# A change to a kernel

A Trainium2 kernel in Tile. Each change is traced through the code before it is run; then its result is given, and at the end why.

## The inputs

From the reference program:

~~~python
D_MODEL = 1024
BATCH = 1
SEQ = 128
DEPTH = 1
DEC_BATCH = 1
DEC_SEQ = 1024
PAST_LEN = 128
GRID_W = 64
MLA_HEADS = 8
Q_LORA = 384
KV_LORA = 256
QK_NOPE = 64
QK_ROPE = 32
V_DIM = 64
QK_SCALE = (QK_NOPE + QK_ROPE) ** -0.5
QBLK = 128
ROPE_BASE = 10000.0
HG_HEADS = 8
HG_DK = 64
HG_DV = 64
CHUNK = 16
D_FF = 2816
EPS = 1e-6
N_MOD = 9
MLA_W = MLA_HEADS * V_DIM
HG_KW = HG_HEADS * HG_DK
HG_W = HG_HEADS * HG_DV
IN_SPLITS = (Q_LORA, KV_LORA, QK_ROPE, HG_KW, HG_KW, HG_KW, HG_W, HG_W, D_MODEL, D_MODEL)
D_IN = Q_LORA + KV_LORA + QK_ROPE + 3 * HG_KW + 2 * HG_W + 2 * D_MODEL
kernel_name = "hybrid_mla_hgrn2_prefix_dit_step"
_drawn_inputs = setup_inputs
def setup_inputs(seed: int = 0) -> dict:
    key = jax.random.key(seed)
    ks = list(jax.random.split(key, 32))
    D = D_MODEL
    def nrm(shape, s=1.0):
        return s * jax.random.normal(ks.pop(), shape, jnp.float32)
    def gain(shape):
        return 1.0 + nrm(shape, 0.1)
    return {
        "x_prompt": nrm((BATCH, SEQ, D)),
        "x_sample": nrm((DEC_BATCH, DEC_SEQ, D)),
        "cache_ckv": nrm((DEC_BATCH, DEPTH, PAST_LEN, KV_LORA)),
        "cache_krope": nrm((DEC_BATCH, DEPTH, PAST_LEN, QK_ROPE)),
        "state_hgrn": nrm((DEC_BATCH, DEPTH, 2, HG_HEADS, HG_DK, HG_DV), 0.5),
        "c": nrm((DEC_BATCH, D)),
        "c_ctx": nrm((D,)),
        "w_ada": nrm((DEPTH, D, N_MOD * D), 0.5 * D ** -0.5),
        "b_ada": nrm((DEPTH, N_MOD * D), 0.01),
        "norm_g": gain((DEPTH, 3, D)),
        "ffn1_w1": nrm((DEPTH, D, D_FF), D ** -0.5),
        "ffn1_w3": nrm((DEPTH, D, D_FF), D ** -0.5),
        "ffn1_w2": nrm((DEPTH, D_FF, D), D_FF ** -0.5),
        "ffn2_w1": nrm((DEPTH, D, D_FF), D ** -0.5),
        "ffn2_w3": nrm((DEPTH, D, D_FF), D ** -0.5),
        "ffn2_w2": nrm((DEPTH, D_FF, D), D_FF ** -0.5),
        "w_in": nrm((DEPTH, D, D_IN), D ** -0.5),
        "q_norm_g": gain((DEPTH, Q_LORA)),
        "w_qb": nrm((DEPTH, Q_LORA, MLA_HEADS * (QK_NOPE + QK_ROPE)), Q_LORA ** -0.5),
        "kv_norm_g": gain((DEPTH, KV_LORA)),
        "w_kvb": nrm((DEPTH, KV_LORA, MLA_HEADS * (QK_NOPE + V_DIM)), KV_LORA ** -0.5),
        "w_up_attn": nrm((DEPTH, MLA_W, D), MLA_W ** -0.5),
        "hg_gamma": nrm((2, DEPTH + 1, HG_KW), 0.5),
        "hg_norm_g": gain((DEPTH, HG_DV)),
        "w_up_rec": nrm((DEPTH, HG_W, D), HG_W ** -0.5),
        "w_out": nrm((DEPTH, D, D), D ** -0.5),
        "final_g": gain((D,)),
    }
def setup_inputs(seed=0):
    import zlib
    import numpy as np
    out = dict(_drawn_inputs(seed))
    spreads = {}
    factors = {'cache_ckv': 8.0,
     'cache_krope': 8.0,
     'state_hgrn': 8.0,
     'b_ada': 2.716,
     'q_norm_g': 8.0,
     'w_qb': 2.747,
     'hg_norm_g': 5.551}
    for name, (base, spread) in spreads.items():
        noise = np.random.default_rng([zlib.crc32(name.encode()), seed]).standard_normal(out[name].shape)
        drawn = base * np.exp(spread * noise) if base else spread * noise
        out[name] = __import__('jax').numpy.asarray(drawn.astype(out[name].dtype))
    for name, factor in factors.items():
        out[name] = (out[name] * factor).astype(out[name].dtype)
    return out
~~~

## The kernel

This version passes the check below. Parts that the changes do not touch are left out, as marked.

~~~python
from contextlib import ExitStack
from functools import partial
from itertools import chain
import concourse.bass as bass
import concourse.tile as tile
from concourse import mybir
from concourse.bass import ts
F32 = mybir.dt.float32
F32R = mybir.dt.float32r
BF16 = mybir.dt.bfloat16
U8 = mybir.dt.uint8
AF = mybir.ActivationFunctionType
ALU = mybir.AluOpType
AX = mybir.AxisListType
PSUM = bass.MemoryType.PSUM
DRAM = bass.MemoryType.DRAM
P = 128
D = 1024
KT = D // P
TL = 1024
TC = 128
T = TL + TC
TW = T + 8
CW = 384
NCH = T // CW
FF = 2816
NF = FF // P
ORDER = (2, 0, 1)
FINAL = (768, 1152), (0, 512), (512, 768)
G = 32
H = 8
# ... lines 32 to 35 left out
QW = T // 4
QUARTERS = [(q * QW, (q + 1) * QW) for q in range(4)]
QS = 3, 0, 1, 2
QORDER = [QUARTERS[q] for q in QS]
PAIRS = (3, 0), (1, 2)
PLAIN = 4, 3
PRODUCTS = (1, 6, 7, 5, 2, 4, 3)
GROUPS = (3, 2), (7, 3), (13, 3)
# ... lines 44 to 47 left out
    lo, hi = span(c)
# ... lines 49 to 72 left out
class Trunk:
    def __init__(self, tc, a, o):
        self.tc, self.nc, self.a, self.o = tc, tc.nc, a, o
    def run(self):
        self.part, self.mode, self.chunks, self.bg = {}, "ffn1", ORDER, iter(())
        nc, tc, a = self.nc, self.tc, self.a
        with ExitStack() as st:
            self.cp = st.enter_context(tc.tile_pool(name="cp", bufs=1))
            self.wp = st.enter_context(tc.tile_pool(name="wp", bufs=1))
            self.tp = st.enter_context(tc.tile_pool(name="tp", bufs=27))
            self.dp = st.enter_context(tc.tile_pool(name="dp", bufs=1, space=DRAM))
            self.consts()
            self.xs = self.dp.tile([KT, P, T], F32, name="xs")
            self.modt = self.cp.tile([P, 9, KT, 2], F32, name="modt")
            self.gs = self.cp.tile([P, 3, KT, 2], F32, name="gs")
            with ExitStack() as s1:
                self.ffn_pools(s1)
                self.start()
                self.ffn_fast(0, 2, 1)
            self.mode = "mix"
            self.mixer()
            with ExitStack() as s1:
                self.mode = "ffn2"
                self.ffn_pools(s1)
# ... lines 97 to 148 stand in the diff
        return self.tp.tile([P, TW], dt, tag="T", name=name)
    def consts(self):
        nc, cp, a = self.nc, self.cp, self.a
        self.cc = cp.tile([P, KT, 2], F32, name="cc")
        nc.sync.dma_start(self.cc, a["cc"])
        self.vec = cp.tile([P, 126], F32, name="vec")
        nc.sync.dma_start(self.vec, a["vecs"])
        self.ident = cp.tile([P, P], F32, name="ident")
        nc.sync.dma_start(self.ident, a["ident"])
        self.ones = cp.tile([P, P], F32, name="ones")
        nc.vector.memset(self.ones, 1.0 / D)
        self.epst = cp.tile([P, 1], F32, name="epst")
        nc.vector.memset(self.epst, EPS)
        self.bada = self.vec[:, 0:72].rearrange("p (m k) -> p m k", m=9)
        self.ng = self.vec[:, 72:96].rearrange("p (m k) -> p m k", m=3)
# ... lines 164 to 183 left out
    def ffn_pools(self, st):
        tc = self.tc
        self.st = "st", 1
        self.nt, self.hfb = (("hf", 3), 3) if self.mode == "ffn1" else (("sl", 4), 3)
        self.fp = st.enter_context(tc.tile_pool(name="fp", bufs=1, reuse_waits="tile"))
        self.pp = st.enter_context(tc.tile_pool(name="pp", bufs=1, space=PSUM, reuse_waits="tile"))
    def hl(self, raw, shape, eng=None, pin=lambda i: i, home=None):
        if home == "half":
            wh, wl = [[self.half(n, F32R)[:, : D // 2] for _ in range(2)] for n in ("wxh", "wxl")]
            for v in range(2):
                src = raw[:, 0, ts(v, D // 2)]
                self.nc.scalar.copy(wh[v], src)
                self.nc.gpsimd.tensor_sub(wl[v], src, wh[v])
            return wh, wl
        if home == "pieces":
            wh, wl = [self.wp.tile(shape, F32R, tag=t, bufs=3, name=t) for t in ("wh", "wl")]
            for v in range(2):
                k = slice(4 * v, 4 * v + 4)
                self.nc.scalar.copy(wh[:, k], raw[:, k])
                self.nc.vector.tensor_sub(wl[:, k], raw[:, k], wh[:, k])
            return wh, wl
        if home == "low":
            wh, wl = [self.wp.tile(shape, F32R, tag=t, bufs=3, name=t) for t in ("wh", "wl")]
            self.nc.scalar.copy(wh, raw)
            n = shape[1] // 2
            for v in range(2):
                k = ts(v, n)
                self.nc.vector.tensor_sub(wl[:, k], raw[:, k], wh[:, k])
            return wh, wl
        if home:
            wh, wl = [home(n)[:, :D].rearrange("p (o d) -> p o d", o=1) for n in ("wxh", "wxl")]
        else:
            wh = self.wp.tile(shape, F32R, tag="wh", bufs=3, name="wh")
            wl = self.wp.tile(shape, F32R, tag="wl", bufs=3, name="wl")
        pin(self.nc.scalar.copy(wh, raw))
        pin((eng or self.nc.gpsimd).tensor_sub(wl, raw, wh))
        return wh, wl
    def load_w(self, src, kt, m, pin=lambda i: i, home=None):
# ... lines 222 to 258 stand in the diff
        acc = small("adac")[:, : 32 * len(ms)].rearrange("p (m h k s) -> p m h k s", m=len(ms), h=2, k=KT)
        junk = small("junk").bitcast(BF16)[:, :HD]
        w2 = w2("wada")
        ws = [w2[:, :HD], w2[:, HD : 2 * HD]]
        units = [(h, i, k) for h in range(2) for i in range(len(ms)) for k in range(KT)]
        def load(n):
            h, i, k = units[n]
            nc.sync.dma_start(ws[n % 2], a["w_aT"][ms[i] - 2, k, :, ts(h, HD)])
        cs = None
        for n, (h, i, k) in enumerate(units):
            if not i and not k:
                cs = [cb() if cb else self.half("cb")[:, :HD] for _ in range(2)]
                row = [self.half("row")[:, :HD] for _ in range(2)] if cb else cs
                for s in range(2):
                    nc.sync.dma_start(row[s], a["cr"][s : s + 1, ts(h, HD)].to_broadcast([P, HD]))
                if not n:
                    load(0)
# ... lines 276 to 287 left out
            if h and k == KT - 1:
                nc.vector.tensor_add(acc[:, i, 0], acc[:, i, 0], acc[:, i, 1])
                b = self.bada[:, ms[i]].unsqueeze(2).to_broadcast([P, KT, 2])
                nc.vector.tensor_tensor(self.modt[:, ms[i]], acc[:, i, 0], b, ALU.add)
                self.ada_end(ms[i])
            yield
    def ada_end(self, m):
        nc = self.nc
        if m in (2, 8):
            nc.vector.tensor_scalar(self.modt[:, m], self.modt[:, m], 0.5, None, ALU.mult)
        if m % 3 == 1:
            nc.vector.scalar_tensor_tensor(
                self.gs[:, m // 3],
                self.modt[:, m],
                1.0,
                self.ng[:, m // 3].unsqueeze(2).to_broadcast([P, KT, 2]),
                ALU.add,
                ALU.mult,
            )
# ... lines 307 to 318 stand in the diff
        nc = self.nc
        n = QW if self.mode == "ffn2" else CW
        if w > n:
            t = self.half("rt")[:, :w]
        else:
            t = self.fp.tile([P, n], F32, tag="hf", bufs=self.hfb, name="rt")[:, :w]
        nc.scalar.activation(r, ps, AF.Ln, bias=self.epst)
        nc.scalar.activation(r, r, AF.Exp, scale=-0.5)
        nc.vector.scalar_tensor_tensor(t, ps, EPS, r, ALU.add, ALU.mult)
        nc.vector.scalar_tensor_tensor(t, t, -0.5, r, ALU.mult, ALU.mult)
        nc.vector.scalar_tensor_tensor(r if out is None else out, t, 1.5, r, ALU.add, ALU.mult)
    def stat(self, c, k):
        nc = self.nc
        lo, hi = span(c)
        cs, n = slice(lo, hi), hi - lo
        sq = self.fp.tile([P, n], F32, tag="hf", bufs=self.hfb, name="sq")
        nc.scalar.activation(sq, self.x[k][:, cs], AF.Square)
        if k == 0:
            self.part[c] = self.bank("up", "acc", n)
            nc.vector.tensor_copy(self.part[c], sq)
        else:
            acc = self.part[c]
            nc.vector.tensor_add(self.rs[:, cs] if k == KT - 1 else acc, acc, sq)
    def norm(self, c, i):
        nc = self.nc
        lo, hi = span(c)
        cs = slice(lo, hi)
        rs = self.rs[:, cs]
        if self.mode != "mix":
            rs = self.bank("ps1", "rsp", hi - lo)
        last = self.mode == "mix"
# ... lines 350 to 355 left out
        for k in range(KT):
            t = self.fp.tile([P, hi - lo], F32, tag=self.nt[0], bufs=self.nt[1], name="xn")
            if last:
                for a, b, s in segs(c):
                    v, th, tl = t[:, a - lo : b - lo], self.xh[k][:, a:b], self.xl[k][:, a:b]
                    g, sh = self.gs[:, i, k, s : s + 1], self.modt[:, 3 * i, k, s : s + 1]
# ... lines 362 to 364 left out
                    nc.vector.scalar_tensor_tensor(tl, v, sh, th, ALU.add, ALU.subtract)
                yield
                continue
            nc.vector.tensor_mul(t, self.x[k][:, cs], rs)
            for a, b, s in segs(c):
                v = t[:, a - lo : b - lo]
                g, sh = self.gs[:, i, k, s : s + 1], self.modt[:, 3 * i, k, s : s + 1]
                nc.scalar.activation(v, v, AF.Identity, scale=g, bias=sh)
            if i == 2:
                q, r, j = self.place(c)
                nc.sync.dma_start(self.hd[r, k % 4][:, 2 * (k // 4) + j], t)
                th, tl = [v[:, k % 4] for v in self.B[q][k // 4]]
            else:
                th, tl = self.xh[k][:, cs], self.xl[k][:, cs]
            nc.scalar.copy(th, t)
            nc.gpsimd.tensor_sub(tl, t, th)
            yield
    def place(self, c):
# ... lines 383 to 404 stand in the diff
        lo, hi = span(c)
        ps = self.pp.tile([P, hi - lo], F32, tag=self.st[0], bufs=self.st[1], name="nps")
        rs = self.rs[:, lo:hi]
        self.nc.tensor.matmul(ps, self.ones, rs, start=True, stop=True)
        self.rstd(rs, ps, hi - lo, out)
    def split(self, q, k, pin):
        nc = self.nc
        for lo, hi, s in segs(QUARTERS[q]):
            g = self.gs[:, 0, k, s : s + 1]
            xv = self.x[k][:, lo:hi]
            hv, lv = [t[:, k % 4, lo - q * QW : hi - q * QW] for t in self.B[q][k // 4]]
            pin(nc.scalar.activation(hv, xv, AF.Identity, scale=g))
            pin(nc.vector.scalar_tensor_tensor(lv, xv, g, hv, ALU.mult, ALU.subtract))
    def mm3(self, ps, terms, start=True, stop=True, pin=lambda i: i):
        nc = self.nc
        n = len(terms)
        for i, (wh, wl, xh, xl) in enumerate(terms):
            pin(nc.tensor.matmul(ps, wh, xh, start=start and i == 0, stop=False))
            pin(nc.tensor.matmul(ps, wh, xl, start=False, stop=False))
            pin(nc.tensor.matmul(ps, wl, xh, start=False, stop=stop and i == n - 1))
    def dense(self, w, c, tag, bufs, m=P):
# ... lines 426 to 431 left out
    def dense_g(self, w, c, tag, bufs, m=P):
        wh, wl = w
        ps = self.pp.tile([m, CW], F32, tag=tag, bufs=bufs, name=tag)
        cs = slice(c * CW, (c + 1) * CW)
# ... lines 436 to 440 left out
    def down(self, ws, hs, gm, c, m, tag="dn", bufs=3):
        nc = self.nc
        lo, hi = span(c)
        cs = slice(lo, hi)
        ps = self.pp.tile([P, hi - lo], F32, tag=tag, bufs=bufs, name=tag)
# ... lines 446 to 455 left out
    def down_group(self, w2, fs, hs, gm, ws=None):
        ws = ws or [self.load_w(w2[f], 1, D) for f in fs]
# ... lines 458 to 463 left out
    def down_last(self, w2, fs, hs, gm, nxt, early={}):
# ... lines 465 to 468 left out
        ws = [early.get(i) or self.load_w(w2[fs[i]], 1, D, home=spare if i == 3 else None) for i in o]
# ... lines 470 to 491 left out
    def down_final(self, ws, hs, gm):
        nc, pin = self.nc, self.tc.keep_in_program_order
        self.lnexp()
        fin = iter(())
        for lo, hi in FINAL:
            n, first, last = hi - lo, (lo, hi) == FINAL[0], (lo, hi) == FINAL[-1]
            steps = (0, 0, 1, 0, 1, 2, 2, 0) if last else (0, 0, 1, 1, 2, 2, 2, 2)
            acc = self.rs[:, lo:hi]
            pend, stat, early = [], None, {}
# ... lines 501 to 503 left out
            if first:
                for m in range(3):
                    early[m] = self.pp.tile([P, n], F32, tag="dn", bufs=3, name="dn")
                    self.mm3(early[m], terms(m)[:3], stop=False, pin=pin)
            for m in range(KT):
# ... lines 509 to 512 left out
                    ps = self.pp.tile([P, n], F32, tag="dn", bufs=3, name="dn")
# ... lines 514 to 517 left out
                for a, b, s in ((lo, min(hi, TL), 0), (max(lo, TL), hi, 1)):
                    if a < b:
                        xv = self.x[m][:, a:b]
                        g = self.modt[:, gm, m, s : s + 1]
                        pin(nc.vector.scalar_tensor_tensor(xv, ps[:, a - lo : b - lo], g, xv, ALU.mult, ALU.add))
                xv = self.x[m][:, lo:hi]
                sq = self.half("sq")[:, :n] if m else acc
                pin(nc.scalar.activation(sq, xv, AF.Square))
                if last and m > 3:
                    pend.append(sq)
                    if m == 4:
                        stat = self.pp.tile([P, n], F32, tag="up", bufs=3, name="nps")
# ... lines 530 to 549 left out
    def final(self, lo, hi, pin, ps=None):
# ... lines 551 to 553 left out
            ps = self.pp.tile([P, n], F32, tag="st", bufs=1, name="nps")
            pin(nc.tensor.matmul(ps, self.ones, r, start=True, stop=True))
        pin(nc.scalar.activation(r, ps, AF.Ln, bias=self.epst))
        pin(nc.scalar.activation(r, r, AF.Exp, scale=-0.5))
# ... lines 558 to 569 left out
        nc, a, cp = self.nc, self.a, self.cp
# ... lines 571 to 582 left out
    def mixer(self):
# ... lines 584 to 590 left out
        with ExitStack() as st:
            self.fp = st.enter_context(tc.tile_pool(name="hp", bufs=1, reuse_waits="tile"))
            self.pp = st.enter_context(tc.tile_pool(name="pp", bufs=1, space=PSUM, reuse_waits="tile"))
            self.st, self.nt, self.hfb = ("sm", 3), ("t", 3), 2
            self.hgrn()
        with ExitStack() as st:
            self.kp = self.fp = st.enter_context(tc.tile_pool(name="kp", bufs=1, reuse_waits="tile"))
            self.pp = st.enter_context(tc.tile_pool(name="pp", bufs=1, space=PSUM, reuse_waits="tile"))
# ... lines 599 to 640 left out
        pt = self.pp.tile([P, CW], F32, tag="sm", bufs=3, name="vt")
# ... lines 642 to 657 left out
        sq = self.tt(F32, "osq")[:, :T]
        nc.scalar.activation(sq, oT[:, :T], AF.Square)
        held, normed = [], []
# ... lines 661 to 687 left out
    def hgrn(self):
        nc, pin = self.nc, self.tc.keep_in_program_order
# ... lines 690 to 693 left out
        A, B = slice(0, 64), slice(64, P)
# ... lines 695 to 726 left out
        for i, _ in enumerate(weave(feed(0))):
# ... lines 728 to 739 left out
        for _ in pre:
# ... lines 741 to 774 left out
        for i, _ in enumerate(work):
# ... lines 776 to 779 left out
        for n, _ in enumerate(self.proj_gate(19, 3, pairs[3])):
# ... lines 781 to 784 left out
        raw = self.wp.tile([P, KT, P], F32, tag="raw", bufs=2, name="raw")
# ... lines 786 to 796 left out
    def tmp(self, n, bufs=1, sh=(P, CW)):
        return self.fp.tile(list(sh), F32, tag=n, bufs=bufs, name=n)
    def scan_pre(self, d, b):
        nc = self.nc
        fs, q, QP, hh = d["f"], d["pair"]["q"], d["QP"], d["h"] % 2
        A, B = slice(0, 64), slice(64, P)
        c0 = b * CW
        X, Y = self.XY
# ... lines 805 to 844 left out
    def scan_lev(self, d, b):
        nc = self.nc
        QP, hh, Gall = d["QP"], d["h"] % 2, d["Gall"]
        A, B = slice(0, 64), slice(64, P)
# ... lines 849 to 875 left out
        for dst, mi, (_, ps) in zip((A1, A2), (0, 1), pair):
# ... lines 877 to 917 left out
        pt = self.pp.tile([P, 3, P], F32, tag="sm", bufs=3, name="kt")
# ... lines 919 to 931 left out
    def scan_out(self, d):
        nc = self.nc
        h, V, QP, Gall, S, dS = d["h"], d["pair"]["V"], d["QP"], d["Gall"], d["S"], d["dS"]
        A, B = slice(0, 64), slice(64, P)
# ... lines 936 to 959 left out
        cs = slice(c * CW, (c + 1) * CW)
        ps = self.pp.tile([P, CW], F32, tag="sm", bufs=3, name="ops")
# ... lines 962 to 964 left out
    def attn(self):
# ... lines 966 to 975 left out
        with tc.tile_pool(name="np", bufs=1, reuse_waits="tile") as self.fp:
# ... lines 977 to 1030 left out
        with tc.tile_pool(name="ap", bufs=1, reuse_waits="tile") as self.fp:
# ... lines 1032 to 1054 left out
        for i, _ in enumerate(weave([v0, q0])):
            if i % 2 == 0:
                next(sums)
        for _, ql in Q:
            nc.gpsimd.memset(ql[96:97, :TL].bitcast(F32), 0.0)
        clear_v(Vs[0])
        for _ in weave([rowmax(0, 0), q1]):
            next(sums, None)
        for _ in sums:
# ... lines 1064 to 1088 left out
        for _ in pre:
# ... lines 1090 to 1094 left out
        ws = [self.load_w(self.a["w_in"][i0 + i], KT, P) for i in range(n)]
        def unit(c):
            tt = self.fp.tile([P, T], F32, tag="nt", bufs=2, name="nt")
            sq = self.fp.tile([P, 2, CW], F32, tag="nsq", bufs=2, name="nsq")
            for i in range(n):
                t = tt[:, ts(i, CW)]
                ps = self.proj(ws[i], c)
                nc.vector.tensor_copy(t, ps)
                nc.scalar.activation(sq[:, min(i, 1)], ps, AF.Square)
                if i:
                    nc.gpsimd.tensor_add(sq[:, 0], sq[:, 0], sq[:, 1])
            yield
            ps = self.pp.tile([P, CW], F32, tag="mx", bufs=2, name="nps")
            nc.tensor.matmul(ps, ones, sq[:, 0], start=True, stop=True)
            r = sq[:, 1]
            self.rstd(r, ps)
            for i in range(n):
                t = tt[:, ts(i, CW)]
                nc.vector.scalar_tensor_tensor(t, t, gain[:, i : i + 1], r, ALU.mult, ALU.mult)
                put(i, c, t)
            yield
        return [unit(c) for c in ORDER]
    def rope_key(self, rope, krs, krf, ktc):
        nc = self.nc
        A, R = slice(0, 64), slice(64, 96)
        w = self.load_w(self.a["w_kr"], KT, 64)
        def unit(c):
            t = self.fp.tile([64, CW], F32, tag="krt", bufs=1, name="krt")
            nc.vector.tensor_copy(t, self.proj(w, c, 64))
            for lo, hi, g in segs(c):
                v = t[:, lo - c * CW : hi - c * CW]
                if g:
                    nc.vector.tensor_copy(krf[R, 1], v[0:32])
                    for i in range(4):
                        nc.vector.tensor_copy(ktc[i][R], v[0:32])
                    continue
                u = self.kp.tile([P, 2, CW], F32, tag="u", bufs=2, name="u")[R, :, : hi - lo]
                nc.vector.tensor_mul(u[:, 0], v[0:32], rope[0:32, lo:hi])
                nc.vector.tensor_mul(u[:, 1], v[32:64], rope[32:64, lo:hi])
                nc.vector.tensor_add(u[:, 0], u[:, 0], u[:, 1])
                nc.scalar.copy(krs[0][R, lo:hi], u[:, 0])
                nc.gpsimd.tensor_sub(krs[1][R, lo:hi], u[:, 0], krs[0][R, lo:hi])
            yield
        return [unit(c) for c in ORDER]
    def rec_half(self):
        nc, (lo, hi) = self.nc, REC
# ... lines 1141 to 1154 left out
        ws = [self.load_up(0)]
# ... lines 1156 to 1193 left out
        raw = self.wp.tile([P, 2, P], F32, tag="raw", bufs=2, name="raw")
# ... lines 1195 to 1199 left out
        raw = self.wp.tile([P, 512], F32, tag="raw", bufs=2, name="rkv").rearrange(kv, v=2, k=2)
        for v, n in enumerate(("w_kn", "w_v")):
            nc.sync.dma_start(raw[:, v], a[n][0])
        t = self.wp.tile([P, 1024], F32R, tag="raw", bufs=2, name="wkv")
        wh, wl = [t[:, ts(i, 512)].rearrange(kv, v=2, k=2) for i in range(2)]
# ... lines 1205 to 1209 left out
        raw, wh, wl = w or self.load_kv(self.a["w_v"][p])
        Vc = self.fp.tile([P, P], F32, tag="vc", bufs=2, name="vc")
        ps = self.pp.tile([P, P], F32, tag=tag[0], bufs=tag[1], name="vps")
# ... lines 1213 to 1230 left out
    def keys(self, p, ck, ckc, KT_, ktc, w=None, tag=("mx", 2)):
        nc = self.nc
        raw, wh, wl = w or self.load_kv(self.a["w_kn"][p])
        A = slice(0, 64)
# ... lines 1235 to 1243 left out
        ps = self.pp.tile([P, P], F32, tag=tag[0], bufs=tag[1], name="kps")
# ... lines 1245 to 1249 left out
    def queries(self, h, qn, rope, q, qcs, tag=("mx", 2)):
        nc = self.nc
        A, R = slice(0, 64), slice(64, 96)
# ... lines 1253 to 1294 left out
        pt = self.pp.tile([1, 512], F32, tag="tr", bufs=1, name="mtr")
# ... lines 1296 to 1299 left out
    def av(self):
# ... lines 1301 to 1304 left out
        wh, wl = v[:, 64 * o : 64 * o + P], v[:, 192 + 64 * o : 192 + 64 * o + P]
        nc.tensor.matmul(po, wh, eh, start=(t == 0), stop=False)
        nc.tensor.matmul(po, wl, eh, start=False, stop=False)
        nc.tensor.matmul(po, wh, el, start=False, stop=(t == 8))
        if t < 8:
            return
        A, B = (slice(0, 64), slice(64, P)) if o == 0 else (slice(64, P), slice(0, 64))
# ... lines 1312 to 1345 left out
        ps = self.pp.tile([P, P], F32, tag="tr", bufs=1, name="sps")
        nc.tensor.matmul(ps, qc, ktc, start=True, stop=True)
        sm = lambda t: self.fp.tile([P, 1], F32, tag=t, bufs=1, name=t)
        nm, sums = sm("nm"), sm("sums")
        Pt = self.fp.tile([P, P], F32, tag="pc", bufs=1, name="pc")
        nc.vector.tensor_reduce(nm, ps, AX.X, ALU.max, negate=True)
        nc.scalar.activation(Pt, ps, AF.Exp, bias=nm, accum_out=sums)
# ... lines 1353 to 1355 left out
        pt = self.pp.tile([P, P], F32, tag="tr", bufs=1, name="ptc")
# ... lines 1357 to 1364 left out
    def half(self, name, dt=F32):
        return self.fp.tile([P, 2 * QW], dt, tag="xp", bufs=6, name=name)
    def wide(self, name, dt=F32):
        return self.fp.tile([P, T], dt, tag="hh", bufs=8, name=name)
    def slim(self, name):
        return self.fp.tile([P, QW], F32, tag="sl", bufs=4, name=name)
    def bank(self, tag, name, n=QW):
        return self.pp.tile([P, n], F32, tag=tag, bufs=3 if tag in ("up", "dn") else 1, name=name)
    def merge(self):
        nc, a = self.nc, self.a
        hl = self.mo
# ... lines 1376 to 1381 left out
        def up(m):
            mh, ml = self.wide("mh", F32R), self.wide("ml", F32R)
            wh, wl = [self.wp.tile([P, KT, P], F32R, tag=t, bufs=3, name=t) for t in ("wh", "wl")]
            raw = self.wp.tile([P, 4, P], F32, tag="raw", bufs=2, name="raw")
# ... lines 1386 to 1403 left out
                    t = self.fp.tile([P, QW], F32, tag="hf", bufs=3, name="mt") if i else ps
# ... lines 1405 to 1412 left out
        for m in range(KT):
            if m % 2 and m < KT - 1 and len(pend) > 1:
                homes = None, partial(self.tt, F32R)
                ws = [self.load_w(wo[f], 1, D, home=home) for (f, _), home in zip(pend, homes)]
            elif m == KT - 1:
                early = {i: self.load_w(wo[pend[i][0]], 1, D, home=homes[i]) for i in range(2)}
# ... lines 1419 to 1426 left out
    def alloc_b(self, l):
        def new(q, n):
            w = QW + (2 if l == 0 and q == QS[0] else 0)
            return self.tt(F32R, n)[:, : 4 * w].rearrange("p (k n) -> p k n", k=4)
        self.B = [[(new(q, "bh"), new(q, "bl")) for _ in range(2)] for q in range(4)]
        self.hd = self.dp.tile([2, 4, P, 4, QW], F32, name=f"hd{l}")
    def whole(self):
        nc = self.nc
        for k in range(KT):
            t = self.wide("hx")
            nc.vector.tensor_mul(t, self.x[k][:, :T], self.rs[:, :T])
            for lo, hi, s in ((0, TL, 0), (TL, T, 1)):
                g, sh = self.gs[:, 0, k, s : s + 1], self.modt[:, 0, k, s : s + 1]
# ... lines 1440 to 1455 left out
    def sums(self):
        nc = self.nc
        self.X = [{}, {}]
        for r, (q0, q1) in enumerate(PAIRS):
            new = lambda n: self.wide(n, F32R) if r else self.tt(F32R, n)
            X = self.X[r]
            for i in (6, 7, 5, 4):
                X[i] = [new("xo")[:, :T].rearrange("p (k n) -> p k n", k=4) for _ in range(2)]
            X[1], X[2], X[3] = self.B[q0][0], self.B[q0][1], self.B[q1][1]
        steps = [(r, k) for r in range(2) for k in range(4)]
        def load(r, k):
            t = [self.half("hb") for _ in range(2)]
            for v in range(2):
                nc.sync.dma_start(t[v], self.hd[r, k][:, 2 * v : 2 * v + 2].rearrange("p a b -> p (a b)"))
            return t
        t = load(*steps[0])
        yield
        for n, (r, k) in enumerate(steps):
            X = self.X[r]
            B = [v[:, j * QW : (j + 1) * QW] for v in t for j in range(2)]
            s = [self.half("hd") for _ in range(2)]
            S = [v[:, j * QW : (j + 1) * QW] for v in s for j in range(2)]
            if n + 1 < len(steps):
                t = load(*steps[n + 1])
            nc.vector.tensor_sub(S[0], B[1], B[0])
            nc.vector.tensor_sub(S[2], B[3], B[1])
            nc.vector.tensor_sub(S[1], B[3], S[0])
            nc.vector.tensor_sub(S[3], B[2], S[1])
            yield
            for v in range(4):
                nc.scalar.copy(X[(5, 6, 7, 4)[v]][0][:, k], S[v])
            yield
            for v in range(4):
                hi, lo = X[(5, 6, 7, 4)[v]]
                nc.vector.tensor_sub(lo[:, k], S[v], hi[:, k])
            yield
    def put(self, dst, src):
        self.nc.sync.dma_start(dst, src)
    def plain_block(self, l, f, ws, after):
        nc = self.nc
        order = [(j, q) for j in range(2) for q in QS]
        if f == 0 and l:
            order = [(j, q) for j in range(2) for q in QS[:3]] + [(j, QS[3]) for j in range(2)]
        s, bias = {}, {}
# ... lines 1500 to 1509 stand in the diff
                    terms = [(wh[:, 4 * h + k], wl[:, 4 * h + k], xh[:, k, :n], xl[:, k, :n]) for k in range(4)]
# ... lines 1511 to 1521 stand in the diff
                    nc.scalar.activation(s[q], ps, AF.Silu)
                else:
                    nc.vector.tensor_mul(s[q], ps[:, :QW], self.rs[:, slice(*QUARTERS[q])])
                    for lo, hi, g in segs(QUARTERS[q]):
                        v = s[q][:, lo - q * QW : hi - q * QW]
                        nc.scalar.activation(v, v, AF.Silu, bias=bias[j][:, g : g + 1])
            else:
                if l:
                    nc.vector.tensor_mul(s[q], ps, s[q])
                else:
                    t = self.fp.tile([P, CW], F32, tag="hf", bufs=self.hfb, name="hf")[:, :QW]
                    nc.vector.tensor_mul(t, ps[:, :QW], self.rs[:, slice(*QUARTERS[q])])
                    for lo, hi, g in segs(QUARTERS[q]):
                        v = slice(lo - q * QW, hi - q * QW)
                        b = bias[j][:, g : g + 1]
                        nc.vector.scalar_tensor_tensor(s[q][:, v], t[:, v], b, s[q][:, v], ALU.add, ALU.mult)
# ... lines 1538 to 1541 left out
    def fast_ops(self, l, fs):
        nc = self.nc
        raws, n = [None, None], 0
        def load(f, i):
            t = raws[i] = self.wp.tile([P, 2, 512], F32, tag="raw", bufs=2, name="raw")
            for v, (j, h) in enumerate((((0, 0), (1, 0)), ((1, 1), (0, 1)))[i]):
                src = self.a["w13"][l, f, j][:, 4 * h : 4 * h + 4].rearrange("p k m -> p (k m)")
                nc.sync.dma_start(t[:, v], src)
# ... lines 1550 to 1566 left out
                t = self.wp.tile([P, 2, 512], F32R, tag=("wh", "wl")[n % 2], bufs=3, name="wo")
# ... lines 1568 to 1574 left out
    def fast_block(self, f, r):
# ... lines 1576 to 1582 left out
        for i in PRODUCTS:
# ... lines 1584 to 1588 left out
            xh, xl = X[i]
            for k in range(4):
                for v, (w, x) in enumerate(((wh, xh), (wh, xl), (wl, xh))):
                    first = home == i and k == 0 and v == 0
                    last = k == 3 and v == 2
# ... lines 1594 to 1626 left out
        u = self.fp.tile([P, CW], F32, tag="hf", bufs=self.hfb, name="hp")[:, :QW]
# ... lines 1628 to 1642 left out
                a, b = [self.fp.tile([P, CW], F32, tag="hf", bufs=self.hfb, name="wq") for _ in range(2)]
# ... lines 1644 to 1660 left out
        units = [(j, n, m) for j, n in enumerate(n for _, n in GROUPS) for m in range(KT // 2)]
# ... lines 1662 to 1664 left out
        def load(u, key):
            if u == len(units):
                return
            g, n, m = units[u]
            j, f = sum(v for _, v in GROUPS[:g]), GROUPS[g][0]
            own = g == len(GROUPS) - 1 and m > 0
            part = lambda t, h: t[:, : h * n * P].rearrange("p (h k d) -> p h k d", h=h, k=n)
            if key in (1, 5, 3):
                if own:
                    return
                t = part(self.fp.tile([P, CW], F32, tag="hf", bufs=self.hfb, name="wq"), 1)[:, 0]
                if key == 1:
                    src = rows_of(f, n, 0, m)
                else:
                    src = self.wsum[j : j + n][:, :, m, {5: 1, 3: 3}[key]].rearrange("k p d -> p k d")
                nc.sync.dma_start(t, src)
                nxt[u, key] = t
            elif key == 6:
                t = part(self.wp.tile([P, 1024], F32, tag="raw", bufs=2, name="raw"), 2)
                for v, kind in enumerate((2, 0)):
                    src = rows_of(f, n, 0, 4 * v + m)
                    if not own:
                        src = self.wsum[j : j + n][:, :, m, kind].rearrange("k p d -> p k d")
                    nc.sync.dma_start(t[:, v], src)
                nxt[u, 6], nxt[u, 7] = t[:, 0], t[:, 1]
            else:
                t = part(self.wide("wr"), 2)
                for v in range(2):
                    nc.sync.dma_start(t[:, v], rows_of(f, n, 1, 4 * v + m))
                nxt[u, 2], nxt[u, 4] = t[:, 0], t[:, 1]
# ... lines 1695 to 1703 left out
                    self.fp.tile([P, CW], F32, tag="hf", bufs=self.hfb, name="ws").rearrange("p (k d) -> p k d", k=n)
# ... lines 1705 to 1731 left out
        def load(u):
            i, k = units[u]
            t = self.half("xr")
            nc.sync.dma_start(t, self.xd[j0 + k][:, SLOTS[i]].rearrange("p r n -> p (r n)"))
            raws.append(t)
# ... lines 1737 to 1749 left out
    def down_sweep(self, g, m, X, ops, made, gm, S, after):
        nc = self.nc
        n = GROUPS[g][1]
        first, last = g == 0, g == len(GROUPS) - 1
        banks = {}
        def add(mi, q, src, new=None):
            for lo, hi, s in segs(QUARTERS[q]):
                xv, v = self.x[mi][:, lo:hi], slice(lo - q * QW, hi - q * QW)
# ... lines 1758 to 1795 left out
    def down_fast(self, w2, X, xg, ops, made, load_x, load_h, split_h, gm, nxt):
        S = [self.tt(F32, "su")[:, :T].rearrange("p (m n) -> p m n", m=4) for _ in range(2)]
        rest = [2, *range(PLAIN[1] + 16, NF)]
        pend, ws = [], []
        self.folds = []
        for g, (f, n) in enumerate(GROUPS):
            new = {} if g else X
            last = g == len(GROUPS) - 1
# ... lines 1804 to 1835 left out
            X = new
# ... lines 1837 to 1846 left out
    def ffn_fast(self, l, gm, nxt):
# ... lines 1848 to 1852 left out
        if l:
            self.xd = self.dp.tile([sum(n for _, n in GROUPS), P, 7, 2, QW], F32, name="xd")
            self.roles = {f + v: (j, v % 2) for j, f in enumerate(range(GROUPS[0][0], PLAIN[1] + 16, 2)) for v in range(2)}
        sums, ops, made = iter(()), iter(()), []
        steps = iter(()) if l else self.whole()
        for f in range(plain):
            ws = self.pre[f] if l == 0 and f < 2 else [self.load_w(self.a["w13"][l, f, j], KT, P) for j in range(2)]
            if f == 2 - l:
                for _ in steps if l == 0 else self.tail:
                    pass
                sums = self.sums()
            if f == plain - 1:
                ops = self.fast_ops(l, range(plain, NF))
            n = 0
            def after():
# ... lines 1868 to 1876 stand in the diff
                n += 1
            self.plain_block(l, f, ws, after)
        for _ in sums:
            pass
        made = [w for w in made if w]
        self.B = None
        pend, ws, raws = [], [], []
        ada = self.ada_sum((8,) if l else (2, 3, 4, 5), None, partial(self.tt, F32), self.slim)
        tile = partial(self.tt, F32) if l == 0 else self.wide
        split = partial(self.wide, dt=F32R) if l == 0 else partial(self.tt, F32R)
        spare = partial(self.tt, F32R) if l == 0 else partial(self.wide, dt=F32R)
        def load_x(k):
            t = self.tt(F32, f"x{k}")
            nc.sync.dma_start(t[:, :T], self.xs[k] if l else self.a["xT"][k])
# ... lines 1891 to 1900 left out
        def split_h(f, raw):
            new = partial(self.tt, F32R) if f in (16, 17) and not l else split
            hh, hl = new(name="hh")[:, :T], new(name="hl")[:, :T]
# ... lines 1904 to 1914 left out
        sums = self.pair_weights(w2) if l else iter(())
# ... lines 1916 to 1979 left out
def layout(inp):
    import numpy as np
    f = lambda n: np.asarray(inp[n])
    tiles = lambda w: np.ascontiguousarray(
        w.reshape(w.shape[0] // P, P, -1, P).transpose(2, 1, 0, 3)
    )
    cols = lambda v: v.reshape(-1, P).T
    a = {}
    a["xT"] = np.concatenate([f("x_sample")[0].T, f("x_prompt")[0].T], 1).reshape(KT, P, T)
    a["cc"] = np.stack([cols(f("c")[0]), cols(f("c_ctx"))], 2)
    gam = f("hg_gamma").reshape(2, 2, H, 64)
    a["vecs"] = np.concatenate(
        [
            cols(f("b_ada")[0]),
            cols(f("norm_g")[0].reshape(-1)),
            cols(f("final_g")),
            cols(f("q_norm_g")[0]),
            cols(f("kv_norm_g")[0]),
            np.concatenate([f("hg_norm_g")[0]] * 2)[:, None],
            gam[:, 0].transpose(0, 2, 1).reshape(P, H),
            gam[:, 1].transpose(0, 2, 1).reshape(P, H),
# ... lines 2001 to 2007 stand in the diff
        [np.stack([tiles(f(f"ffn{l}_w1")[0]), tiles(f(f"ffn{l}_w3")[0])], 1) for l in (1, 2)]
    )
    a["w2"] = np.stack([f(f"ffn{l}_w2")[0].reshape(NF, P, 1, D) for l in (1, 2)])
    wi = f("w_in")[0]
    o = np.cumsum([0, 384, 256, 32, 512, 512, 512, 512, 512, 1024, 1024])
    qc, kvc, kr, hq, hff, hfb, hi, hgt, ga, gr = [wi[:, o[i] : o[i + 1]] for i in range(10)]
    sl = lambda w, i, n: w[:, i * n : (i + 1) * n]
    ws = []
    for p in range(4):
        for h in (2 * p, 2 * p + 1):
            ws += [sl(hff, h, 64), sl(hfb, h, 64)]
# ... lines 2019 to 2022 left out
    a["w_kr"] = np.concatenate([kr, kr[:, swap]], 1).reshape(KT, P, 64).transpose(1, 0, 2)
    wq = f("w_qb")[0].reshape(384, H, 96)
# ... lines 2025 to 2088 left out
~~~

## The check

Each version is built for the chip and then run in the instruction-level simulator with its race detector on. The run must end, and the outputs must be finite and agree with the reference within bounds. A version can fail by a data race, a semaphore race, a deadlock, NaN or inf, wrong values, a read of memory that it has not written, or a refusal by the build. The simulator fills memory that was never written with NaN and refuses most reads of bytes that still belong to an earlier tile. Tile gives a tile its slot at its first write; tiles of one tag take their slots in the order in which the code first writes them, while other ready work may be reordered; a deadlock over slots is found when the kernel is built.

## Change 1, to the kernel above

~~~diff
--- before.py
+++ after.py
@@ -97,52 +97,116 @@
                 self.merge()
                 self.ffn_fast(1, 8, 3)
     def start(self):
-        nc, a, pp = self.nc, self.a, self.pp
-        self.sc = self.fp.tile([P, KT, 32], F32, name="sc")
-        nc.vector.memset(self.sc, 0.0)
-        nc.scalar.activation(self.sc[:, :, 0:2], self.cc, AF.Silu)
+        nc, a, pp, fp = self.nc, self.a, self.pp, self.fp
         pin = self.tc.keep_in_program_order
-        wada = lambda k: self.wide("wada")
-        raw = [self.wide("raw0")[:, :D].rearrange("p (k m) -> p k m", k=KT) for _ in range(2)]
+        sc = fp.tile([P, KT, 32], F32, name="sc")
+        nc.vector.memset(sc, 0.0)
+        nc.scalar.activation(sc[:, :, 0:2], self.cc, AF.Silu)
+        sel = fp.tile([P, 2, 2], F32, name="sel")
+        iv = self.ident.rearrange("p (v h r) -> p v h r", v=2, h=2)
+        nc.vector.tensor_add(sel, iv[:, :, 0, 0:2], iv[:, :, 1, 0:2])
+        b1 = fp.tile([P, KT], F32, name="b1")
+        nc.vector.tensor_scalar(b1, self.bada[:, 1], 1.0, None, ALU.add)
+        raw = [self.wp.tile([P, KT, P], F32, tag="raw", bufs=2, name="raw") for _ in range(2)]
         self.x = [self.tt(F32, f"x{k}") for k in range(KT)]
         self.new_rs()
+        self.alloc_b(0)
+        wa = {}
+        def load(what):
+            for c in what:
+                if c in "ab":
+                    j = "ab".index(c)
+                    pin(nc.sync.dma_start(raw[j], a["w13"][0, 0, j]))
+                elif c == "w":
+                    k = len(wa)
+                    wa[k] = [self.wide("wada")[:, :D].rearrange("p (k n) -> p k n", k=KT) for _ in range(2)]
+                    for v in range(2):
+                        pin(nc.sync.dma_start(wa[k][v], a["w_a01"][k, v]))
+                else:
+                    k = int(c)
+                    pin(nc.sync.dma_start(self.x[k][:, :T], a["xT"][k]))
+        def sums(k):
+            ps = pp.tile([P, P], F32, tag="ps1", bufs=1, name="adap")
+            for i in range(4):
+                for g in range(4):
+                    n = 4 * (g % 2) + i
+                    pin(
+                        nc.tensor.matmul(
+                            ps[32 * g : 32 * g + 32, :],
+                            sc[:, n, :],
+                            wa[k][g // 2][:, n, :],
+                            start=(i == 0),
+                            stop=(i == 3),
+                            tile_position=(0, 32 * g),
+                            skip_group_check=True,
+                        )
+                    )
+            row = fp.tile([P, P], F32, tag="hf", bufs=self.hfb, name="adar")
+            pin(nc.scalar.copy(row, ps))
+            return row
+        def vectors(k, row):
+            ps = pp.tile([P, 2, 2], F32, tag="ps1", bufs=1, name="adat")
+            pin(nc.tensor.matmul(ps, row, sel, start=True, stop=True))
+            ng = self.ng[:, 0, k : k + 1].to_broadcast([P, 2])
+            pin(nc.vector.scalar_tensor_tensor(self.gs[:, 0, k], ps[:, 1], b1[:, k : k + 1], ng, ALU.add, ALU.mult))
+            sh = self.modt[:, 0, k]
+            pin(nc.vector.tensor_scalar(sh, ps[:, 0], self.bada[:, 0, k : k + 1], None, ALU.add))
+            hi, lo = [t[:, k % 4, QW : QW + 2] for t in self.B[QS[0]][k // 4]]
+            pin(nc.vector.tensor_copy(hi, sh))
+            pin(nc.vector.tensor_sub(lo, sh, hi))
+        def square(k):
+            for v in range(2):
+                c = ts(v, 2 * QW)
+                sq = self.rs[:, c] if k == 0 else self.half("sq")
+                pin(nc.scalar.activation(sq, self.x[k][:, c], AF.Square))
+                if k:
+                    pin((nc.vector if k == KT - 1 else nc.gpsimd).tensor_add(self.rs[:, c], self.rs[:, c], sq))
+        load("a0wb1w")
+        ws = [self.hl(raw[j], [P, KT, P], nc.vector, pin) for j in range(2)]
+        square(0)
+        vectors(0, sums(0))
+        rest = iter(("2w", "3w", "4w", "5w", "6w", "7w", "", ""))
+        homes = {(0, 3): "up", (1, 3): "dn", (0, 0): "up", (1, 0): "dn", (0, 1): "up", (1, 1): "dn", (0, 2): "st"}
+        cols = {q: QW + 2 * (q == QS[0]) for q in QS}
+        ps = {u: self.bank(t, "ps", cols[u[1]]) for u, t in homes.items()}
+        def unit(j, q, k):
+            (wh, wl), (xh, xl), n = ws[j], self.B[q][k // 4], cols[q]
+            term = wh[:, k], wl[:, k], xh[:, k % 4, :n], xl[:, k % 4, :n]
+            self.mm3(ps[j, q], [term], start=k == 0, stop=k == KT - 1, pin=pin)
+        var = []
+        def stat(c):
+            p = pp.tile([P, CW], F32, tag="ps1", bufs=1, name="nps")
+            cs = slice(c * CW, (c + 1) * CW)
+            pin(nc.tensor.matmul(p, self.ones, self.rs[:, cs], start=True, stop=True))
+            v = fp.tile([P, CW], F32, tag="hf", bufs=self.hfb, name="var")
+            pin(nc.scalar.copy(v, p))
+            var.append((self.rs[:, cs], v))
         for k in range(KT):
-            nc.sync.dma_start(self.x[k][:, :T], a["xT"][k])
-            if k in (2, 4):
-                nc.sync.dma_start(raw[k // 2 - 1], a["w13"][0, 0, k // 2 - 1])
+            load(next(rest))
+            last = k == KT - 1
+            for i, q in enumerate(QS):
+                self.split(q, k, pin)
+                unit(0, q, k)
+                if q != QS[-1]:
+                    unit(1, q, k)
+                if last:
+                    if i < 3:
+                        stat(ORDER[i])
+                elif i == 0:
+                    row = sums(k + 1)
+                elif i == 1:
+                    vectors(k + 1, row)
+            if not last:
+                square(k + 1)
+        w1 = self.load_w(a["w13"][0, 1, 0], KT, P, pin)
+        ps[1, QS[-1]] = self.bank("ps1", "ps")
         for k in range(KT):
-            for c in ORDER:
-                self.stat_first(c, k, pin)
-        self.stat_three(pin)
-        ws = [self.hl(raw[j], [P, KT, P], nc.vector, pin) for j in range(2)]
-        for _ in self.ada_pe(1, wada, pin):
-            pass
-        self.alloc_b(0)
-        units = [(0, q) for q in QS] + [(1, q) for q in QS[:2]]
-        ps = {u: self.bank(("up", "dn")[i // 3], "ps") for i, u in enumerate(units)}
-        m0 = self.ada_pe(0, wada, pin)
-        for k in range(KT):
-            for q in QS:
-                self.split(q, k, pin)
-            if k == KT - 1:
-                w1 = self.load_w(a["w13"][0, 1, 0], KT, P, pin)
-            for j, q in units:
-                (wh, wl), (xh, xl) = ws[j], self.B[q][k // 4]
-                term = wh[:, k], wl[:, k], xh[:, k % 4, :QW], xl[:, k % 4, :QW]
-                self.mm3(ps[j, q], [term], start=k == 0, stop=k == KT - 1)
-            for _ in range((0, 0, 0, 1, 2, 2, 2, 1)[k]):
-                next(m0)
-        next(m0, None)
+            unit(1, QS[-1], k)
+        self.lnexp()
+        for r, v in var:
+            self.rstd(r, v)
         self.pre = ws, (w1, self.load_w(a["w13"][0, 1, 1], KT, P, pin))
-        self.shift()
-        self.early, self.bias = ps, []
-        for j in range(2):
-            pb = pp.tile([P, 2], F32, tag="ps1", bufs=1, name="pb")
-            for k in range(KT):
-                nc.tensor.matmul(pb, raw[j][:, k], self.modt[:, 0, k], start=k == 0, stop=k == KT - 1)
-            bias = self.cp.tile([P, 2], F32, tag="bias", bufs=6, name="bias")
-            nc.vector.tensor_copy(bias, pb)
-            self.bias.append(bias)
+        self.early = ps
     def new_rs(self):
         self.rs = self.tt(F32, "rs")
     def tt(self, dt, name):
@@ -222,37 +286,6 @@
         raw = self.wp.tile([P, kt, m], F32, tag="raw", bufs=2, name="raw")
         pin(self.nc.sync.dma_start(raw, src))
         return self.hl(raw, [P, kt, m], None, pin, home)
-    def ada_pe(self, m, buf, pin=lambda i: i):
-        nc, a = self.nc, self.a
-        ps = self.pp.tile([P, 256], F32, tag="ps1", bufs=1, name="adap")
-        for k in range(KT):
-            w = buf(k)[:, :D]
-            pin(nc.sync.dma_start(w, a["w_ada"][k * P : (k + 1) * P, m * D : (m + 1) * D]))
-            for g in range(4):
-                pin(
-                    nc.tensor.matmul(
-                        ps[32 * g : 32 * g + 32, :],
-                        self.sc[:, k, :],
-                        w[:, 256 * g : 256 * g + 256],
-                        start=(k == 0),
-                        stop=(k == KT - 1),
-                        tile_position=(0, 32 * g),
-                        skip_group_check=True,
-                    )
-                )
-            yield
-        row = self.fp.tile([P, 256], F32, tag="hf", bufs=self.hfb, name="adar")
-        nc.scalar.copy(row, ps)
-        pt = self.pp.tile([P, 2, P], F32, tag="ps1", bufs=1, name="adat")
-        for q in range(2):
-            nc.tensor.transpose(pt[:, q, :], row[:, q * P : (q + 1) * P], self.ident)
-        nc.vector.tensor_tensor(
-            self.modt[:, m].rearrange("p (g q) j -> p q g j", q=2),
-            pt.rearrange("p q (g r) -> p q g r", r=32)[:, :, :, 0:2],
-            self.bada[:, m].rearrange("p (g q) -> p q g", q=2).unsqueeze(3).to_broadcast([P, 2, 4, 2]),
-            ALU.add,
-        )
-        self.ada_end(m)
     def ada_sum(self, ms, cb, w2, small):
         nc, a = self.nc, self.a
         HD = D // 2
@@ -307,12 +340,6 @@
     def alloc_h(self):
         hl = [(self.tt(F32R, f"xh{k}"), self.tt(F32R, f"xl{k}")) for k in range(KT)]
         self.xh, self.xl = zip(*hl)
-    def shift(self):
-        for k in range(KT):
-            sh = self.modt[:, 0, k, :]
-            hi, lo = [t[:, k % 4, QW : QW + 2] for t in self.B[QS[0]][k // 4]]
-            self.nc.vector.tensor_copy(hi, sh)
-            self.nc.vector.tensor_sub(lo, sh, hi)
     def lnexp(self):
         self.tc.keep_in_program_order(self.nc.scalar.preload_act_table_set("natural_log_exp_and_others"))
     def rstd(self, r, ps, w=CW, out=None):
@@ -383,22 +410,6 @@
         q = c[0] // QW
         r = int(q in PAIRS[1])
         return q, r, PAIRS[r].index(q)
-    def stat_first(self, c, k, pin):
-        nc = self.nc
-        cs = slice(c * CW, (c + 1) * CW)
-        xv, acc = self.x[k][:, cs], self.rs[:, cs]
-        sq = acc if k == 0 else self.fp.tile([P, CW], F32, tag="hf", bufs=self.hfb, name="sq")
-        pin(nc.scalar.activation(sq, xv, AF.Square))
-        if k:
-            pin(nc.vector.tensor_add(acc, acc, sq))
-    def stat_three(self, pin):
-        nc = self.nc
-        ps = [self.bank(t, "nps", CW) for t in ("st", "up", "dn")]
-        for c, p in zip(ORDER, ps):
-            pin(nc.tensor.matmul(p, self.ones, self.rs[:, c * CW : (c + 1) * CW], start=True, stop=True))
-        self.lnexp()
-        for c, p in zip(ORDER, ps):
-            self.rstd(self.rs[:, c * CW : (c + 1) * CW], p)
     def stat_end(self, c, out=None):
         if c == self.chunks[0]:
             self.lnexp()
@@ -1500,10 +1511,10 @@
         early = not l and not f
         for j, q in order:
             wh, wl = ws[j]
-            if early and (j, q) in self.early:
+            n = QW + (2 if not l and q == QS[0] else 0)
+            if early:
                 ps = self.early[j, q]
             else:
-                n = QW + (2 if not l and f and q == QS[0] else 0)
                 ps = self.bank("up", "ps", n)
                 for h in range(2):
                     xh, xl = self.B[q][h]
@@ -1511,11 +1522,9 @@
                     self.mm3(ps, terms, start=h == 0, stop=h == 1)
                     if h == 0:
                         after()
-                if n > QW:
-                    bias[j] = self.cp.tile([P, 2], F32, tag="bias", bufs=6, name="bias")
-                    nc.vector.tensor_copy(bias[j], ps[:, QW:n])
-            if early:
-                bias[j] = self.bias[j]
+            if n > QW:
+                bias[j] = self.cp.tile([P, 2], F32, tag="bias", bufs=6, name="bias")
+                nc.vector.tensor_copy(bias[j], ps[:, QW:n])
             if j == 0:
                 s[q] = self.slim("sl")
                 if l:
@@ -1868,9 +1877,9 @@
                 nonlocal n
                 if l and f == 0:
                     next(self.tail, None)
-                elif f < 2 - l:
+                elif f == 1 - l:
                     next(steps, None)
-                else:
+                elif f:
                     next(sums, None)
                 if f == plain - 1 and n > 7 and n % 2:
                     made.append(next(ops))
@@ -2001,7 +2010,7 @@
         ],
         1,
     )
-    a["w_ada"] = f("w_ada")[0]
+    a["w_a01"] = f("w_ada")[0][:, : 2 * D].reshape(KT, P, 2, KT, P).transpose(3, 2, 1, 0, 4)
     a["w_aT"] = f("w_ada")[0][:, 2 * D :].T.reshape(7, KT, P, D)
     a["cr"] = np.concatenate([f("c"), f("c_ctx")[None]])
     a["w13"] = np.stack(
~~~

### Trace

1. The hunks in order.
- `start` is rewritten. It adds `sel` and `b1` in `fp`. `raw` moves to `wp` tag "raw". `alloc_b(0)` comes earlier, and the `wada` tiles are tag "hh". New PSUM tiles `adap`, `adat` and `nps` use tag "ps1"; seven product banks use "up", "dn" and "st", and the eighth uses "ps1". New SBUF tiles `adar` and `var` use tag "hf", and `sq` uses tag "xp".
- `ada_pe`, `shift`, `stat_first` and `stat_three` are removed.
- `plain_block`: all eight units of f = 0 come from `self.early`, and `bias` is copied from columns 288:290 of the bank for q = QS[0] = 3.
- `after`: the stepping conditions change.
- `layout`: `w_ada` becomes `w_a01`.

2. Layout and `load`. The array is reshaped to (ki, p, v, ko, m) and transposed by (3,2,1,0,4) into (ko, v, p, ki, m). `a["w_a01"][k, v]` is thus [128, 8, 128], which matches the destination `[:, :D]` viewed as (k n) with k = 8. The source reaches column 2D, so v = 0 is the shift and v = 1 the scale. `load("a0wb1w")` brings raw[0], x0, wa[0], raw[1], x1 and wa[1]. At k = 0 "2w" brings x2 and wa[2]; at k = 5 "7w" brings x7 and wa[7]; the last two strings are empty. `sums(k + 1)` at trip k needs wa[k+1], which is loaded one trip ahead. No reader precedes its load.

3. Does `sums` contract the right pieces? For g = 0..3, n = 4*(g%2)+i and the tile is `wa[k][g // 2]`. Quadrants 0 and 1 hold the two halves of v = 0, and quadrants 2 and 3 those of v = 1. Each quadrant starts its own group with i == 0. The Trainium skill's page on PSUM says the clear covers the bank on the quadrants written, so four quadrants in one bank are independent. All 128 partitions of `ps` are written, since `sc` has 32 columns, zeroed first.

`sel` is ident[p, 64v+s] + ident[p, 64v+32+s], so the second matmul adds both halves into [128, v, s]. `ps[:, 1]` goes into `gs` with 1 + bias, times `ng`; `ps[:, 0]` goes into `modt` with the bias. Each Vector instruction has one PSUM tensor input. Values and operands hold.

4. Are the shift columns written before use? `new(q, n)` gives width 290 for q = 3. `vectors(0, ...)` writes columns 288:290 of slice 0 before the main loop, and `vectors(k+1, row)` at i == 1 writes those of the next k before trip k+1. `unit(j, 3, k)` uses n = 290, the shape of `bank(t, "ps", 290)`. Closed by `cols = {q: QW + 2 * (q == QS[0]) for q in QS}`.

5. PSUM banks. "up" holds (0,3), (0,0), (0,1); "dn" holds (1,3), (1,0), (1,1); "st" holds (0,2). That is seven, and "ps1" makes eight. "ps1" turns over as adap, adat, ..., three `nps`, then (1,2). Each predecessor has its reader (`scalar.copy`, the Vector pair, or `copy(v, p)`) before the next writer in code order, so it releases. No cycle is found here.

6. `tp` has 27 slots: eight x, one rs and sixteen B make 25. Tag "xp" has 6 slots and each `sq` is consumed at once. `raw` has 2 slots, and the `hl` of both tiles reads them before `w1` takes the third. "wh"/"wl" have 3 slots each: ws[0], ws[1], w1. The fourth follows the last `unit` of ws[0], so it can be released without reference to itself.

7. Is `rs` complete when summed? `square(0)` writes both 576-column halves of `rs` directly, and `square(7)` runs at the end of trip k = 6. `stat(ORDER[i])` runs only in trip 7, covering chunks 2, 0 and 1. The sums are complete.

8. Now tag "hf". `ffn_pools` sets `self.nt, self.hfb = (("hf", 3), 3)` in mode "ffn1", so there are three slots. Rows `adar` for k = 0..7 pass through and are released after `vectors(k, row)`. In trip 7 come, in code order:
- `stat(2)`: v0 by `pin(nc.scalar.copy(v, p))`;
- `stat(0)`: v1;
- `stat(1)`: v2.

Nothing reads any of the three until after the loop: `var.append((self.rs[:, cs], v))`. When v2 has been written, all three slots hold v0, v1 and v2.

9. Then `for r, v in var: self.rstd(r, v)`. Does `rstd` need an "hf" slot? It takes w = CW = 384, and n = CW since the mode is not "ffn2". `if w > n` is false, so the branch is `t = self.fp.tile([P, n], F32, tag="hf", bufs=self.hfb, name="rt")`, a fourth tile of the tag.

Its first write is `nc.vector.scalar_tensor_tensor(t, ps, EPS, r, ALU.add, ALU.mult)`, where `ps` is v0. The same instruction is v0's last reader. The preceding `activation(r, ps, AF.Ln, ...)` also reads v0 but does not finish it.

10. Can some other slot become free for t? v1 and v2 are read only by the second and third `rstd` calls. Their own `t` tiles come after this one in the tag's order, and the last read of v1 is itself the write of the second `t`. So the release of v0 waits for an instruction that waits for a slot. v1 and v2 wait for later tiles of the same tag.

Could reordering help? The tag's tiles are first written in code order, so no. In the replaced code `rstd` received PSUM banks ("st", "up", "dn") as `ps`, so no "hf" slot was held by its input; the move to SBUF `var` tiles creates the circle.

11. Remaining places. In `plain_block` with f = 0, all (j, q) are keys of `self.early` once (1, 2) is added, and `bias[j]` is set at q = 3, which stands first in QS, before its use by the later q. In `after`, f == 0 with l = 0 now steps nothing, f == 1 steps `steps`, and f == 2 drains the rest before `sums`. These show no fault.

12. Weighing. Operands, values, PSUM order and first reads hold. The three `var` tiles fill all three "hf" slots, and the write of the fourth tile is the last read of the first. This is independent of timing and is met while the kernel is built, before any simulation. The forecast is a slot deadlock.

Verdict before the run: it deadlocks (chance of passing: 3 in 100).

### Result

The version deadlocked.

~~~text
DeadlockException: Deadlock detected!
Tile rt_728 (needed by I-731, InstTensorScalarPtr from kernel.py::354) is waiting for a slot of tag 'hf' of pool 'fp' (bufs=3); all of that tag's slots are held by var_665, var_677, var_689.
Tile ps_787 (needed by I-788, InstMatmult from kernel.py::433) is waiting for a slot of tag 'up' of pool 'pp' (bufs=3); all of that tag's slots are held by ps_182, ps_184, ps_186.
Tile wh_1093 (needed by I-1095, InstTensorCopy from kernel.py::282) is waiting for a slot of tag 'wh' (without tag= or offset=, a tile's tag is its name) of pool 'wp' (bufs=3); all of that tag's slots are held by wh_1087, wh_698, wh_748.
Tile raw_1447 (needed by I-1448, InstDMACopy from kernel.py::287) is waiting for a slot of tag 'raw' (without tag= or offset=, a tile's tag is its name) of pool 'wp' (bufs=2); all of that tag's slots are held by raw_1091, raw_1441.
If the tiles on a line above must be live at the same time, raise bufs= for their tag or give some of them another tag.
  line 2085, in kernel: with tile.TileContext(nc) as tc:
~~~

## Trying a fix

Steps 8 to 10 found it: `rt_728` is the `t` of the first `rstd`, and `var_665`, `var_677` and `var_689` are the three `var` copies on "hf". The copies need slots outside that tag; "xp" already has six, with every `sq` consumed.

~~~diff
--- before.py
+++ after.py
@@ -179,5 +179,5 @@
             cs = slice(c * CW, (c + 1) * CW)
             pin(nc.tensor.matmul(p, self.ones, self.rs[:, cs], start=True, stop=True))
-            v = fp.tile([P, CW], F32, tag="hf", bufs=self.hfb, name="var")
+            v = self.half("var")[:, :CW]
             pin(nc.scalar.copy(v, p))
             var.append((self.rs[:, cs], v))
~~~

The three copies take three of the six "xp" slots, last read in `rstd`, and no "xp" tile is first written between them and those reads. `rt` then needs only "hf" slots that the `adar` rows have released. The tag keeps its size, so no space is added. The waits on "up", "wh" and "raw" look like consequences, since the block reads the banks only after `rs`. A hidden numeric fault or race remains the risk. Chance of passing: 85 in 100.

The patched version passed the check.

The pass confirms that moving the three copies out of "hf" is enough, and no second fault shows; the patched version was not run on a chip. The patch cures the fault for the check. It keeps the whole change and gives up only three of the six "xp" slots until `rstd` has read them. Raising `self.hfb` for this mode, together with the 3 in `self.nt`, is another place to mend, at the cost of space, and was not tested.

## Why change 1 failed

The rule, from the code and the message: a slot is free only after the last reader of its tile, so a helper's first write to its scratch tile cannot also be the read that must free the slot for it.

On a chip. The build stops while the instructions are being ordered, so no program exists and nothing reaches a chip.

The trace in hindsight. Steps 8 to 10 decided it, and they hold. The verdict rested on no left-out line.

To carry over. When a change moves a helper's input into a new tile, compare its pool tag with the helper's scratch tag, and count against `bufs` the tiles of that tag whose last read has not come before the helper first writes its scratch.
